# A change to a kernel

A Trainium2 kernel in Tile for eight cores. Each change is traced through the code before it is run; then its result is given, and at the end why.

## The inputs

From the reference program:

~~~python
D_MODEL = 2048
BATCH = 1
SEQ = 512
DEPTH = 1
N_MIXERS = 3
HEAD_DIM = 64
N_HEADS = D_MODEL // HEAD_DIM
N_KV = N_HEADS // 8
GQA_GROUP = N_HEADS // N_KV
Q_DIM = N_HEADS * HEAD_DIM
KV_DIM = N_KV * HEAD_DIM
ATTN_SCALE = HEAD_DIM ** -0.5
BLOCK = 128
SWA_WINDOW = 128
DIL_PATTERNS = ((128, 1), (512, 4), (2048, 16))
N_DIL = len(DIL_PATTERNS)
IDX_HEADS = 16
IDX_DIM = 64
TOPK_MAX = 256
D_FF = 256 * math.ceil(8 * D_MODEL / (3 * 256))
DEEPNORM_ALPHA = (2 * DEPTH) ** 0.25
DEEPNORM_BETA = (8 * DEPTH) ** -0.25
LN_EPS = 1e-5
A_IN = Q_DIM + 2 * KV_DIM
B_IN = N_DIL * (Q_DIM + 2 * KV_DIM)
C_SPLITS = (Q_DIM, Q_DIM + KV_DIM, Q_DIM + 2 * KV_DIM,
            Q_DIM + 2 * KV_DIM + IDX_HEADS * IDX_DIM,
            Q_DIM + 2 * KV_DIM + IDX_HEADS * IDX_DIM + IDX_DIM)
C_IN = C_SPLITS[-1] + IDX_HEADS
kernel_name = 'hybrid_swa_dilated_dsa_deepnorm'
_drawn_inputs = setup_float32
def setup_float32(seed: int = 0) -> dict:
    key = jax.random.key(0)
    ks = jax.random.split(key, 12)
    n_a, n_b, n_c = (_n_layers_of(m) for m in range(N_MIXERS))
    def nrm(k, shape, scale):
        return jax.random.normal(k, shape, jnp.float32) * scale
    out_scale = Q_DIM ** -0.5 * DEEPNORM_BETA
    return {
        'x': nrm(ks[0], (BATCH, SEQ, D_MODEL), 1.0),
        'a_w_in': nrm(ks[1], (n_a, D_MODEL, A_IN), D_MODEL ** -0.5),
        'a_sinks': nrm(ks[2], (n_a, N_HEADS), 0.5),
        'a_w_out': nrm(ks[3], (n_a, Q_DIM, D_MODEL), out_scale),
        'b_w_in': nrm(ks[4], (n_b, D_MODEL, B_IN), D_MODEL ** -0.5),
        'b_w_out': nrm(ks[5], (n_b, Q_DIM, D_MODEL), out_scale),
        'c_w_in': nrm(ks[6], (n_c, D_MODEL, C_IN), D_MODEL ** -0.5),
        'c_w_out': nrm(ks[7], (n_c, Q_DIM, D_MODEL), out_scale),
        'ln_g': 1.0 + nrm(ks[8], (DEPTH, 2, D_MODEL), 0.02),
        'ln_b': nrm(ks[9], (DEPTH, 2, D_MODEL), 0.02),
        'ffn_w_gate_up': nrm(ks[10], (DEPTH, D_MODEL, 2 * D_FF), D_MODEL ** -0.5),
        'ffn_w_down': nrm(ks[11], (DEPTH, D_FF, D_MODEL), D_FF ** -0.5 * DEEPNORM_BETA),
    }
def setup_float32(seed=0):
    import zlib
    import numpy as np
    out = dict(_drawn_inputs(seed))
    spreads = {}
    factors = {'a_sinks': 3.987}
    for name, (base, spread) in spreads.items():
        noise = np.random.default_rng([zlib.crc32(name.encode()), seed]).standard_normal(out[name].shape)
        drawn = base * np.exp(spread * noise) if base else spread * noise
        out[name] = __import__('jax').numpy.asarray(drawn.astype(out[name].dtype))
    for name, factor in factors.items():
        out[name] = (out[name] * factor).astype(out[name].dtype)
    return out
def setup_inputs():
    return {k: jnp.asarray(v).astype(jnp.bfloat16) for k, v in setup_float32(0).items()}
~~~

## The kernel

This version passes the check below.

~~~python
import numpy as np
import concourse.bass as bass
from concourse import mybir
BF = mybir.dt.bfloat16
F32 = mybir.dt.float32
A = mybir.AluOpType
F = mybir.ActivationFunctionType
AX = mybir.AxisListType
ALPHA = float(2.0 ** 0.25)
EPS = 1e-5
D = 2048
KC = 16
NQ = 4
ALL = [list(range(8))]
def input_shard_spec():
    eight = ("core_a", "core_b", "hbm")
    return {
        "a_sinks": (None, eight),
        "a_w_out": (None, None, eight),
        "ffn_w_down": (None, None, eight),
    }
def kernel(tc, ins, outs):
    with tc.manual_schedule():
        _body(tc, ins, outs)
def _body(tc, ins, outs):
    nc = tc.nc
    x, w_in, sinks = ins["x"], ins["a_w_in"], ins["a_sinks"]
    w_out, w_gu, w_dn = ins["a_w_out"], ins["ffn_w_gate_up"], ins["ffn_w_down"]
    ln_g, ln_b = ins["ln_g"], ins["ln_b"]
    out = outs[0]
    slopes_np = (2.0 ** (-8.0 * np.arange(1, 33) / 32)).astype(np.float32).reshape(8, 4)
    slopes_d = nc.inline_tensor(slopes_np, name="alibi_slopes")
    def bs(q):
        return slice(q * 128, (q + 1) * 128)
    def kp(ap):
        return ap.rearrange("(k p) c -> p k c", p=128)
    def after(inst, dep):
        tc.add_manual_dep(inst.ins, dep.ins.name, mybir.DependencyInfo(mybir.DependencyClass.Sync, mybir.DependencyReason.DATA), reason="load order")
    with (
        tc.sbuf_pool(name="w", bufs=1) as wp,
        tc.sbuf_pool(name="c", bufs=1) as cp,
        tc.sbuf_pool(name="t", bufs=2) as tp,
        tc.sbuf_pool(name="cc", bufs=1) as ccp,
        tc.psum_pool(name="ps", bufs=1) as pp,
    ):
        def ps(shape, dt, tag):
            return pp.tile(shape, dt, name="ps_" + tag, tag=tag, bufs={"tr": 2, "sc": 2, "mm": 3, "st": 1}[tag])
        oT = [ccp.tile([128, 8, 2, 128], BF, name=f"oT{q}") for q in range(NQ)]
        zT = ccp.tile([128, NQ, KC, 130], BF, name="zT")
        st = ccp.tile([128, NQ, 8, 2], F32, name="st")
        hTa = ccp.tile([128, 40, 512], BF, name="hTa")
        hT = [hTa[:, 8 * j:8 * j + 8, :] for j in range(5)]
        xT = hTa[:, 0:16, :]
        xs = [hTa[:, 16 + 4 * q:20 + 4 * q, :].rearrange("p a f -> p (a f)") for q in range(NQ)]
        hTt = ccp.tile([128, 8, 256], BF, name="hTt")
        st2 = ccp.tile([128, NQ, 8, 6], F32, name="st2")
        wkv = hTa[:, 36:40, :].rearrange("p a (s c) -> p (a s) c", s=4).rearrange("p (s k) c -> p s k c", k=2)
        yall = [oT[t][:].rearrange("p r c f -> p r (c f)") for t in range(NQ)]
        shared = [t[:] for t in oT] + [zT[:], st[:], hTa[:], hTt[:], st2[:]]
        with tc.collective(replica_groups=ALL, shared_outs=shared, sems=30) as cc:
            sems = list(cc.sems)
            def send(dst, src, pat, kind="repeat"):
                s = sems.pop(0)
                inc = cc.remote_dma_broadcast_einops(dst, src, remote_sem=s, **{kind: pat})
                cc.wait_inc(s, inc, acquire=[dst])
            def ld(o, i, eng=None):
                return (eng or nc.sync).dma_start(out=o, in_=i)
            front_cm = tc.sbuf_pool(name="front", bufs=1)
            fp = front_cm.__enter__()
            kvr = oT[3][:].rearrange("p r c f -> p (r c f)")[:, 0:1024].rearrange("p (k c) -> p k c", k=2)
            kvd = hTa[:, 32:36, :].rearrange("p a (s c) -> p (a s) c", s=4).rearrange("p (s k) c -> p s k c", k=2)
            wq = fp.tile([128, KC, 256], BF, name="wq")
            wo = fp.tile([128, KC, 256], BF, name="wo")
            wg = wp.tile([128, KC, 640], BF, name="wg")
            wu = wp.tile([128, KC, 640], BF, name="wu")
            wt = wp.tile([128, KC, 256], BF, name="wt")
            sp = nc.sync.partition_id()
            ld(kvr, w_in[0, bass.ds(sp * 256, 256), 2048:2560].rearrange("(k p) c -> p k c", p=128))
            ld(xs[0], x[0, 0:128, :])
            for i in range(4):
                ld(wq[:, 4 * i:4 * i + 4, :], kp(w_in[0, 512 * i:512 * i + 512, bass.ds(sp * 256, 256)]))
            for q in range(1, NQ):
                ld(xs[q], x[0, q * 128:(q + 1) * 128, :])
            for i in range(2):
                ld(wo[:, 8 * i:8 * i + 8, :], kp(w_out[0, 1024 * i:1024 * i + 1024, :]))
            ap_ = nc.scalar.partition_id()
            slope = cp.tile([128, 4], F32, name="slope")
            ld(slope[:], slopes_d[bass.ds(ap_, 1), :].rearrange("a h -> (a h)").partition_broadcast(128), nc.scalar)
            sk_b = cp.tile([128, 4], BF, name="sk_b")
            ld(sk_b[:], sinks[0, :].partition_broadcast(128), nc.scalar)
            gbr = cp.tile([36, 128], BF, name="gbr")
            ld(gbr[0:16, :], ln_g[0, 0, :].rearrange("(k p) -> k p", p=128), nc.scalar)
            ld(gbr[16:32, :], ln_b[0, 0, :].rearrange("(k p) -> k p", p=128), nc.scalar)
            ld(gbr[32:34, :], ln_g[0, 0, bass.ds(ap_ * 256, 256)].rearrange("(k p) -> k p", p=128), nc.scalar)
            ld(gbr[34:36, :], ln_b[0, 0, bass.ds(ap_ * 256, 256)].rearrange("(k p) -> k p", p=128), nc.scalar)
            ident_b = cp.tile([128, 128], BF, name="ident_b")
            nc.vector.memset(ident_b[:], 0.0)
            nc.gpsimd.affine_select(out=ident_b[:], in_=ident_b[:], compare_op=A.not_equal, fill=1.0, base=0, pattern=[[-1, 128]], channel_multiplier=1)
            ones_b = cp.tile([128, 2], BF, name="ones_b")
            nc.vector.memset(ones_b[:], 1.0)
            ones_f = cp.tile([128, 128], F32, name="ones_f")
            nc.vector.memset(ones_f[:], 1.0)
            mhalf = cp.tile([128, 2], F32, name="mhalf")
            nc.vector.memset(mhalf[:], -0.5)
            for kk in range(2):
                for part in range(2):
                    o = kvd[:, :, kk, part * 64:part * 64 + 64].rearrange("p (g b) c -> p g b c", b=2)
                    i = kvr[:, kk, part * 256:part * 256 + 256].rearrange("p (g c) -> p g c", g=4).unsqueeze(2).to_broadcast([128, 4, 2, 64])
                    nc.vector.tensor_copy(o, i)
            send(wkv, kvd, "R p S k c -> S p R k c", kind="rearrange")
            dm = cp.tile([128, 256], F32, name="dm")
            nc.gpsimd.iota(dm[:], pattern=[[1, 256]], base=-128, channel_multiplier=-1, allow_small_or_imprecise_dtypes=True)
            nc.gpsimd.affine_select(out=dm[:], in_=dm[:], compare_op=A.is_ge, fill=-1e30, base=128, pattern=[[-1, 256]], channel_multiplier=1)
            nc.gpsimd.affine_select(out=dm[:], in_=dm[:], compare_op=A.is_ge, fill=-1e30, base=-1, pattern=[[1, 256]], channel_multiplier=-1)
            bias = cp.tile([128, 4, 256], F32, name="bias")
            sink = cp.tile([128, 4], F32, name="sink")
            qT = cp.tile([128, 2, 512], BF, name="qT")
            kT = cp.tile([128, 512], BF, name="kT")
            vT = cp.tile([128, 512], BF, name="vT")
            v = cp.tile([128, NQ, 64], BF, name="v")
            def transposes(q):
                for hf in range(2):
                    p = ps([128, 8, 128], BF, "tr")
                    for k in range(8):
                        kk = hf * 8 + k
                        nc.tensor.transpose(p[:, k, :], xs[q][:, kk * 128:(kk + 1) * 128], ident_b[:])
                    if hf == 0:
                        nc.vector.tensor_copy(xT[:, 0:8, bs(q)], p[:])
                    else:
                        nc.scalar.copy(xT[:, 8:16, bs(q)], p[:])
            def qkv(q):
                p = ps([128, 2, 128], F32, "mm")
                for c in range(2):
                    for k in range(KC):
                        nc.tensor.matmul(p[:, c, :], lhsT=wq[:, k, c * 128:(c + 1) * 128], rhs=xT[:, k, bs(q)], start=(k == 0), stop=(k == KC - 1))
                nc.scalar.activation(out=qT[:, :, bs(q)], in_=p[:], func=F.Copy, scale=0.125)
                p = ps([128, 128], F32, "mm")
                for k in range(KC):
                    nc.tensor.matmul(p[:], lhsT=wkv[:, k // 2, k % 2, :], rhs=xT[:, k, bs(q)], start=(k == 0), stop=(k == KC - 1))
                nc.vector.tensor_copy(kT[0:64, bs(q)], p[0:64, :])
                nc.scalar.copy(kT[64:128, bs(q)], p[0:64, :])
                nc.vector.tensor_copy(vT[64:128, bs(q)], p[64:128, :])
            def vtrans(q):
                vp = ps([128, 64], BF, "tr")
                nc.tensor.transpose(vp[:], vT[64:128, bs(q)], ident_b[64:128, 64:128])
                nc.vector.tensor_copy(v[:, q, :], vp[:])
            att = {}
            def scores(n):
                k0 = 0 if n else 1
                W = (2 - k0) * 128
                ks = slice((n - 1 + k0) * 128, (n + 1) * 128)
                s_sb = tp.tile([128, 4, 256], F32, name="s_sb")
                m = tp.tile([128, 4], F32, name="m")
                den = tp.tile([128, 4], F32, name="den")
                nm = tp.tile([128, 4], F32, name="nm")
                es = tp.tile([128, 4], F32, name="es")
                r = tp.tile([128, 4], F32, name="r")
                pb = tp.tile([128, 4, 256], BF, name="pb")
                for pr in range(2):
                    for j in range(2):
                        h = pr * 2 + j
                        sp_ = ps([128, 256], F32, "sc")
                        nc.tensor.matmul(sp_[:, 0:W], lhsT=qT[64 * j:64 * j + 64, pr, bs(n)], rhs=kT[64 * j:64 * j + 64, ks], start=True, stop=True)
                        nc.vector.tensor_tensor_reduce(out=s_sb[:, h, 0:W], in0=sp_[:, 0:W], in1=bias[:, h, k0 * 128:256], scale=1.0,
                                                       scalar=sink[:, h:h + 1], op0=A.add, op1=A.max, accum_out=m[:, h:h + 1])
                        nc.vector.tensor_scalar(out=nm[:, h:h + 1], in0=m[:, h:h + 1], scalar1=-1.0, scalar2=None, op0=A.mult)
                        nc.scalar.activation(out=pb[:, h, 0:W], in_=s_sb[:, h, 0:W], func=F.Exp, bias=nm[:, h:h + 1], accum_out=den[:, h:h + 1])
                nc.vector.tensor_tensor(out=es[:], in0=sink[:], in1=m[:], op=A.subtract)
                nc.scalar.activation(out=es[:], in_=es[:], func=F.Exp)
                nc.vector.tensor_tensor(out=r[:], in0=den[:], in1=es[:], op=A.add)
                nc.vector.reciprocal(out=r[:], in_=r[:])
                for h in range(4):
                    nc.vector.tensor_scalar(out=pb[:, h, 0:W], in0=pb[:, h, 0:W], scalar1=r[:, h:h + 1], scalar2=None, op0=A.mult)
                att[n] = (pb, k0)
            def ptrans(n):
                pb, k0 = att[n]
                pt = tp.tile([128, 2, 4, 128], BF, name="pt")
                for kb in range(2 - k0):
                    pt_ps = ps([128, 4, 128], BF, "tr")
                    for h in range(4):
                        nc.tensor.transpose(pt_ps[:, h, :], pb[:, h, kb * 128:(kb + 1) * 128], ident_b[:])
                    if kb == 0:
                        nc.scalar.copy(pt[:, kb], pt_ps[:])
                    else:
                        nc.vector.tensor_copy(pt[:, kb], pt_ps[:])
                att[n] = (pt, k0)
            marks = {}
            def pv(n):
                pt, k0 = att[n]
                nk = 2 - k0
                o_ps = ps([128, 2, 128], F32, "st")
                for j in range(2):
                    for kb in range(nk):
                        nc.tensor.matmul(o_ps[64 * j:64 * j + 64, :, :], lhsT=v[:, n - nk + 1 + kb, :], rhs=pt[:, kb, j::2, :],
                                         start=(kb == 0), stop=(kb == nk - 1))
                oo = tp.tile([128, 2, 128], BF, name="oo")
                marks["o", n] = nc.scalar.copy(oo[:], o_ps[:])
                send(oT[n][:], oo[:], "R p c f -> S p R c f")
            xTo = cp.tile([128, 2, 512], BF, name="xTo")
            bc = cp.tile([128, NQ, 2, 128], F32, name="bc")
            ax1 = cp.tile([128, NQ, 2, 128], BF, name="ax1")
            zk = [cp.tile([128, 2, 128], BF, name=f"zk{q}") for q in range(NQ)]
            gbc = cp.tile([128, 36], F32, name="gbc")
            gba = cp.tile([128, 4], F32, name="gba")
            ident_f = cp.tile([128, 128], F32, name="ident_f")
            def outproj(q):
                p = ps([128, 2, 128], F32, "mm")
                for c in range(2):
                    for k in range(KC):
                        nc.tensor.matmul(p[:, c, :], lhsT=wo[:, k, c * 128:(c + 1) * 128], rhs=oT[q][:, k // 2, k % 2, :], start=(k == 0), stop=(k == KC - 1))
                z = zk[q]
                nc.vector.scalar_tensor_tensor(out=z[:], in0=xTo[:, :, bs(q)], scalar=ALPHA, in1=p[:], op0=A.mult, op1=A.add)
                zg = tp.tile([128, 2, 128], BF, name="zg")
                for c in range(2):
                    marks["z", q] = nc.vector.tensor_scalar(out=zg[:, c, :], in0=z[:, c, :], scalar1=gbc[:, 32 + c:33 + c], scalar2=None, op0=A.mult)
                send(zT[:, q, :, 0:128].rearrange("p (r c) f -> p r c f", c=2), zg[:], "R p c f -> S p R c f")
                z2 = tp.tile([128, 2, 128], BF, name="z2")
                nc.scalar.activation(out=z2[:], in_=z[:], func=F.Square)
                sps = ps([128, 2], F32, "st")
                for c in range(2):
                    nc.tensor.matmul(sps[:, 0:1], lhsT=z[:, c, :], rhs=ones_b[:, 0:1], start=(c == 0), stop=(c == 1))
                for c in range(2):
                    nc.tensor.matmul(sps[:, 1:2], lhsT=z2[:, c, :], rhs=ones_b[:, 0:1], start=(c == 0), stop=(c == 1))
                so = tp.tile([128, 2], F32, name="so")
                nc.vector.tensor_copy(so[:], sps[:])
                send(st[:, q], so[:], "R p f -> S p R f")
            def ln1(q):
                mv = tp.tile([128, 2], F32, name="mv")
                nc.vector.tensor_reduce(out=mv[:], in_=st[:, q].rearrange("p r f -> p f r"), axis=AX.X, op=A.add)
                nc.vector.tensor_scalar(out=mv[:], in0=mv[:], scalar1=1.0 / D, scalar2=None, op0=A.mult)
                t = tp.tile([128, 1], F32, name="t1")
                nc.vector.tensor_tensor(out=t[:], in0=mv[:, 0:1], in1=mv[:, 0:1], op=A.mult)
                rs = tp.tile([128, 1], F32, name="rs1")
                nc.vector.scalar_tensor_tensor(out=rs[:], in0=mv[:, 1:2], scalar=EPS, in1=t[:], op0=A.add, op1=A.subtract)
                nc.gpsimd.tensor_tensor(out=rs[:], in0=rs[:], in1=mhalf[:, 0:1], op=A.pow)
                dg = tp.tile([128, 2, 128], F32, name="dg")
                nc.vector.tensor_scalar(out=dg[:, 0, :], in0=ident_f[:], scalar1=mv[:, 0:1], scalar2=None, op0=A.mult)
                nc.vector.tensor_scalar(out=dg[:, 1, :], in0=ident_f[:], scalar1=rs[:], scalar2=None, op0=A.mult)
                p = ps([128, 2, 128], F32, "st")
                nc.tensor.matmul(p[:], lhsT=ones_f[:], rhs=dg[:], start=True, stop=True)
                nc.scalar.copy(bc[:, q], p[:])
            def resid(q):
                for c in range(2):
                    t2 = tp.tile([128, 128], F32, name="t2")
                    nc.gpsimd.tensor_tensor(out=t2[:], in0=zk[q][:, c, :], in1=bc[:, q, 0, :], op=A.subtract)
                    nc.gpsimd.tensor_tensor(out=t2[:], in0=t2[:], in1=bc[:, q, 1, :], op=A.mult)
                    nc.gpsimd.tensor_scalar(out=ax1[:, q, c, :], in0=t2[:], scalar1=gba[:, c:c + 1], scalar2=gba[:, 2 + c:3 + c], op0=A.mult, op1=A.add)
            csb = cp.tile([128, 12, 2], F32, name="csb")
            def up(w, j, i, hf, tag):
                p = ps([128, 258], F32, tag)
                n0 = 130 if hf == 0 else 128
                for qq in range(2):
                    q = hf * 2 + qq
                    N = 130 if q == 0 else 128
                    o0 = n0 if qq else 0
                    for k in range(KC):
                        nc.tensor.matmul(p[:, o0:o0 + N], lhsT=w[:, k, j * 128:(j + 1) * 128], rhs=zT[:, q, k, 0:N], start=(k == 0), stop=(k == KC - 1))
                if hf == 0:
                    nc.vector.tensor_scalar(out=csb[:, 2 * j + i, 0:1], in0=p[:, 128:129], scalar1=-1.0, scalar2=None, op0=A.mult)
                    nc.vector.tensor_copy(csb[:, 2 * j + i, 1:2], p[:, 129:130])
                    return bass.AP(tensor=p[:].tensor, offset=p[:].offset, ap=[p[:].ap[0], [130, 2], [1, 128]])
                return p[:, 0:256].rearrange("p (q t) -> p q t", t=128)
            def evac(j, pg, pu, mu, rstd, hout):
                vals = []
                for i, ps_ in ((0, pg), (1, pu)):
                    a = tp.tile([128, 256], F32, name=f"ev{i}")
                    av = a[:].rearrange("p (q t) -> p q t", t=128)
                    nc.vector.scalar_tensor_tensor(out=av, in0=mu, scalar=csb[:, 2 * j + i, 0:1], in1=ps_, op0=A.mult, op1=A.add)
                    nc.vector.tensor_tensor(out=av, in0=av, in1=rstd, op=A.mult)
                    vals.append(a)
                sg = tp.tile([128, 256], F32, name="sg")
                nc.scalar.activation(out=sg[:], in_=vals[0][:], func=F.Silu, bias=csb[:, 2 * j, 1:2])
                return nc.vector.scalar_tensor_tensor(out=hout, in0=vals[1][:], scalar=csb[:, 2 * j + 1, 1:2], in1=sg[:], op0=A.add, op1=A.mult)
            hjs = {}
            def evac_own(j, hf, pg, pu):
                if hf == 0:
                    hjs[j] = tp.tile([128, 512], BF, name="hj", bufs=3)
                marks["h", j] = evac(j, pg, pu, bc[:, 2 * hf:2 * hf + 2, 0, :], bc[:, 2 * hf:2 * hf + 2, 1, :], hjs[j][:, hf * 256:(hf + 1) * 256])
                if hf == 1:
                    send(hT[j], hjs[j][:], "R p f -> S p R f")
            transposes(0)
            nc.vector.tensor_copy(sink[:], sk_b[:])
            for h in range(4):
                nc.vector.tensor_scalar(out=bias[:, h, :], in0=dm[:], scalar1=slope[:, h:h + 1], scalar2=None, op0=A.mult)
            qkv(0)
            transposes(1)
            vtrans(0)
            scores(0)
            qkv(1)
            ptrans(0)
            transposes(2)
            vtrans(1)
            scores(1)
            pv(0)
            qkv(2)
            ptrans(1)
            transposes(3)
            vtrans(2)
            scores(2)
            pv(1)
            gb_ps = ps([128, 36], BF, "tr")
            nc.tensor.transpose(gb_ps[:], gbr[:], ident_b[0:36, 0:36])
            nc.vector.tensor_copy(gbc[:], gb_ps[:])
            nc.vector.tensor_scalar(out=gba[:], in0=gbc[:, 32:36], scalar1=ALPHA, scalar2=None, op0=A.mult)
            nc.vector.tensor_copy(ident_f[:], ident_b[:])
            nc.vector.tensor_copy(zT[:, 0, :, 128:130], gbc[:, 0:32].rearrange("p (t k) -> p k t", t=2))
            ld(xTo[:], xT[:, bass.ds(sp * 2, 2), :])
            l = ld(wg[:, :, 0:256], kp(w_gu[0, :, bass.ds(sp * 640, 256)]))
            after(l, marks["o", 0])
            qkv(3)
            ptrans(2)
            vtrans(3)
            scores(3)
            pv(2)
            l = ld(wu[:, :, 0:256], kp(w_gu[0, :, bass.ds(sp * 640 + 5632, 256)]))
            after(l, marks["o", 1])
            outproj(0)
            ptrans(3)
            outproj(1)
            pv(3)
            ln1(0)
            ln1(1)
            g0 = up(wg, 0, 0, 0, "mm")
            g1 = up(wg, 1, 0, 0, "mm")
            outproj(2)
            u0 = up(wu, 0, 1, 0, "sc")
            evac_own(0, 0, g0, u0)
            outproj(3)
            u1 = up(wu, 1, 1, 0, "sc")
            evac_own(1, 0, g1, u1)
            ln1(2)
            ln1(3)
            for w, o in ((wg, 0), (wu, 5632)):
                for kh in range(2):
                    l = ld(w[:, 8 * kh:8 * kh + 8, 256:640], kp(w_gu[0, 1024 * kh:1024 * kh + 1024, bass.ds(sp * 640 + (o + 256), 384)]))
                    after(l, marks["z", 3])
            for i in range(2):
                ld(wt[:, :, 128 * i:128 * i + 128], kp(w_gu[0, :, bass.ds((sp // 2) * 128 + (5120 + 5632 * i), 128)]))
            g2 = cp.tile([128, 256], BF, name="g2")
            ld(g2[:], ln_g[0, 1, bass.ds(sp * 256, 256)].partition_broadcast(128))
            b2 = cp.tile([128, 256], BF, name="b2")
            ld(b2[:], ln_b[0, 1, bass.ds(sp * 256, 256)].partition_broadcast(128))
            for j in range(2):
                g = up(wg, j, 0, 1, "mm")
                u = up(wu, j, 1, 1, "sc")
                evac_own(j, 1, g, u)
            front_cm.__exit__(None, None, None)
            with tc.sbuf_pool(name="back", bufs=1, reuse_waits="tile") as bp:
                wd = bp.tile([128, 44, 256], BF, name="wd")
                for i in range(4):
                    l = ld(wd[:, i * 11:(i + 1) * 11, :], kp(w_dn[0, i * 1408:(i + 1) * 1408, :]))
                    after(l, marks["h", 1])
                resid(0)
                resid(1)
                def own(j):
                    for hf in range(2):
                        tag = "mm" if hf == 0 else "sc"
                        g = up(wg, j, 0, hf, tag)
                        u = up(wu, j, 1, hf, tag)
                        evac_own(j, hf, g, u)
                own(2)
                resid(2)
                resid(3)
                ht = tp.tile([128, 256], BF, name="ht")
                thalf = nc.tensor.partition_id() % 2
                vhalf = nc.vector.partition_id() % 2
                pss = []
                for i in range(2):
                    p = ps([128, 258], F32, "mm")
                    for qq in range(2):
                        for k in range(KC):
                            nc.tensor.matmul(p[:, qq * 128:(qq + 1) * 128], lhsT=wt[:, k, i * 128:(i + 1) * 128],
                                             rhs=zT[:, bass.ds(thalf * 2 + qq, 1), k, 0:128], start=(k == 0), stop=(k == KC - 1))
                    for k in range(KC):
                        nc.tensor.matmul(p[:, 256:258], lhsT=wt[:, k, i * 128:(i + 1) * 128], rhs=zT[:, 0, k, 128:130], start=(k == 0), stop=(k == KC - 1))
                    nc.vector.tensor_scalar(out=csb[:, 10 + i, 0:1], in0=p[:, 256:257], scalar1=-1.0, scalar2=None, op0=A.mult)
                    nc.vector.tensor_copy(csb[:, 10 + i, 1:2], p[:, 257:258])
                    pss.append(p[:, 0:256].rearrange("p (q t) -> p q t", t=128))
                evac(5, pss[0], pss[1], bc[:, bass.ds(vhalf * 2, 2), 0, :], bc[:, bass.ds(vhalf * 2, 2), 1, :], ht[:])
                send(hTt[:], ht[:], "R p f -> S p R f")
                own(3)
                own(4)
                dps = {}
                def down(t, js, first, last):
                    if first:
                        dps[t] = ps([128, 256], F32, "tr" if t < 2 else "mm")
                    p = dps[t]
                    mms = []
                    for j in js:
                        if j == 5:
                            mms += [(hTt[:, 2 * i + t // 2, (t % 2) * 128:(t % 2) * 128 + 128], wd[:, 40 + i, :], p[:]) for i in range(4)]
                            mms += [(ax1[:, t, c, :], ident_b[:], p[:, c * 128:(c + 1) * 128]) for c in range(2)]
                        else:
                            mms += [(hT[j][:, r, bs(t)], wd[:, 5 * r + j, :], p[:]) for r in range(8)]
                    for i, (l_, r_, o_) in enumerate(mms):
                        nc.tensor.matmul(o_, lhsT=l_, rhs=r_, start=(first and i == 0), stop=(last and i == len(mms) - 1), skip_group_check=True)
                fin = {}
                def fin1(t):
                    s6 = tp.tile([128, 6], F32, name="s6")
                    nc.vector.bn_stats(out=s6[:], in_=dps[t][:])
                    send(st2[:, t], s6[:], "R p f -> S p R f")
                def fin2(t):
                    p = dps[t]
                    mv = tp.tile([128, 2], F32, name="mv2")
                    nc.vector.bn_aggr(out=mv[:], in_=st2[:, t].rearrange("p r f -> p (r f)"))
                    rs = tp.tile([128, 1], F32, name="rs2")
                    nc.vector.tensor_scalar(out=rs[:], in0=mv[:, 1:2], scalar1=EPS, scalar2=None, op0=A.add)
                    nc.gpsimd.tensor_tensor(out=rs[:], in0=rs[:], in1=mhalf[:, 0:1], op=A.pow)
                    y1 = tp.tile([128, 256], F32, name="y1")
                    nc.vector.scalar_tensor_tensor(out=y1[:], in0=p[:], scalar=mv[:, 0:1], in1=g2[:], op0=A.subtract, op1=A.mult)
                    y2 = tp.tile([128, 256], BF, name="y2")
                    nc.vector.scalar_tensor_tensor(out=y2[:], in0=y1[:], scalar=rs[:], in1=b2[:], op0=A.mult, op1=A.add)
                    send(yall[t], y2[:], "R p f -> S p R f")
                    nc.sync.dma_start(out=out[0, t * 128:(t + 1) * 128, :], in_=yall[t].rearrange("p r f -> p (r f)"))
                early = [0, 1, 2, 5, 3]
                down(0, early, True, False)
                down(1, early, True, False)
                down(0, [4], False, True)
                fin1(0)
                down(1, [4], False, True)
                fin1(1)
                fin2(0)
                down(2, early + [4], True, True)
                fin2(1)
                fin1(2)
                fin2(2)
                down(3, early + [4], True, True)
                fin1(3)
                fin2(3)
~~~

## The check

Each version is built for the chip and then run in the instruction-level simulator with its race detector on. The run must end, and the outputs must be finite and agree with the reference within bounds. A version can fail by a data race, a semaphore race, a deadlock, NaN or inf, wrong values, a read of memory that it has not written, or a refusal by the build. The simulator fills memory that was never written with NaN and refuses most reads of bytes that still belong to an earlier tile. Tile gives a tile its slot at its first write; tiles of one tag take their slots in the order in which the code first writes them, while other ready work may be reordered; a deadlock over slots is found when the kernel is built. The race detector takes semaphore waits and drains, with what follows from them, as order. Queue order serves between TensorE's matmuls and transposes, except in the row-tile case below; on another engine it does not order a compute instruction's write after an earlier compute instruction's read, whatever the distance. It also counts as data races, when nothing orders them, two engines on one PSUM bank and 32-partition quadrant, reads included; two matmuls from different row tiles of one tiling mode into one bank and quadrant; and two Pool instructions in which different Q7 cores both read or both write the same 16 partitions, the cores being counted from each operand's start partition. A wait on an engine's compute instruction covers its earlier compute instructions. Most reads of SBUF or PSUM bytes last written under another tensor's name are refused, padding included.

## Change 1, to the kernel above

~~~diff
--- before.py
+++ after.py
@@ -51,7 +51,6 @@
         hTa = ccp.tile([128, 40, 512], BF, name="hTa")
         hT = [hTa[:, 8 * j:8 * j + 8, :] for j in range(5)]
         xT = hTa[:, 0:16, :]
-        xs = [hTa[:, 16 + 4 * q:20 + 4 * q, :].rearrange("p a f -> p (a f)") for q in range(NQ)]
         hTt = ccp.tile([128, 8, 256], BF, name="hTt")
         st2 = ccp.tile([128, NQ, 8, 6], F32, name="st2")
         wkv = hTa[:, 36:40, :].rearrange("p a (s c) -> p (a s) c", s=4).rearrange("p (s k) c -> p s k c", k=2)
@@ -74,15 +73,19 @@
             wg = wp.tile([128, KC, 640], BF, name="wg")
             wu = wp.tile([128, KC, 640], BF, name="wu")
             wt = wp.tile([128, KC, 256], BF, name="wt")
+            xs = [wt[:, 8 * q:8 * q + 8, :].rearrange("p a f -> p (a f)") for q in range(2)]
+            xs += [hTa[:, 16 + 4 * q:20 + 4 * q, :].rearrange("p a f -> p (a f)") for q in range(2)]
+            ld(xs[0], x[0, 0:128, :])
             sp = nc.sync.partition_id()
             ld(kvr, w_in[0, bass.ds(sp * 256, 256), 2048:2560].rearrange("(k p) c -> p k c", p=128))
-            ld(xs[0], x[0, 0:128, :])
             for i in range(4):
                 ld(wq[:, 4 * i:4 * i + 4, :], kp(w_in[0, 512 * i:512 * i + 512, bass.ds(sp * 256, 256)]))
             for q in range(1, NQ):
                 ld(xs[q], x[0, q * 128:(q + 1) * 128, :])
             for i in range(2):
                 ld(wo[:, 8 * i:8 * i + 8, :], kp(w_out[0, 1024 * i:1024 * i + 1024, :]))
+            ld(wg[:, :, 0:256], kp(w_gu[0, :, bass.ds(sp * 640, 256)]))
+            ld(wu[:, :, 0:256], kp(w_gu[0, :, bass.ds(sp * 640 + 5632, 256)]))
             ap_ = nc.scalar.partition_id()
             slope = cp.tile([128, 4], F32, name="slope")
             ld(slope[:], slopes_d[bass.ds(ap_, 1), :].rearrange("a h -> (a h)").partition_broadcast(128), nc.scalar)
@@ -96,10 +99,8 @@
             ident_b = cp.tile([128, 128], BF, name="ident_b")
             nc.vector.memset(ident_b[:], 0.0)
             nc.gpsimd.affine_select(out=ident_b[:], in_=ident_b[:], compare_op=A.not_equal, fill=1.0, base=0, pattern=[[-1, 128]], channel_multiplier=1)
-            ones_b = cp.tile([128, 2], BF, name="ones_b")
+            ones_b = cp.tile([128, 128], BF, name="ones_b")
             nc.vector.memset(ones_b[:], 1.0)
-            ones_f = cp.tile([128, 128], F32, name="ones_f")
-            nc.vector.memset(ones_f[:], 1.0)
             mhalf = cp.tile([128, 2], F32, name="mhalf")
             nc.vector.memset(mhalf[:], -0.5)
             for kk in range(2):
@@ -109,14 +110,13 @@
                     nc.vector.tensor_copy(o, i)
             send(wkv, kvd, "R p S k c -> S p R k c", kind="rearrange")
             dm = cp.tile([128, 256], F32, name="dm")
-            nc.gpsimd.iota(dm[:], pattern=[[1, 256]], base=-128, channel_multiplier=-1, allow_small_or_imprecise_dtypes=True)
-            nc.gpsimd.affine_select(out=dm[:], in_=dm[:], compare_op=A.is_ge, fill=-1e30, base=128, pattern=[[-1, 256]], channel_multiplier=1)
-            nc.gpsimd.affine_select(out=dm[:], in_=dm[:], compare_op=A.is_ge, fill=-1e30, base=-1, pattern=[[1, 256]], channel_multiplier=-1)
+            nc.gpsimd.iota(dm[:], pattern=[[-1, 256]], base=128, channel_multiplier=1, allow_small_or_imprecise_dtypes=True)
+            nc.gpsimd.affine_select(out=dm[:], in_=dm[:], compare_op=A.is_ge, fill=1e30, base=128, pattern=[[-1, 256]], channel_multiplier=1)
+            nc.gpsimd.affine_select(out=dm[:], in_=dm[:], compare_op=A.is_ge, fill=1e30, base=-1, pattern=[[1, 256]], channel_multiplier=-1)
             bias = cp.tile([128, 4, 256], F32, name="bias")
             sink = cp.tile([128, 4], F32, name="sink")
             qT = cp.tile([128, 2, 512], BF, name="qT")
             kT = cp.tile([128, 512], BF, name="kT")
-            vT = cp.tile([128, 512], BF, name="vT")
             v = cp.tile([128, NQ, 64], BF, name="v")
             def transposes(q):
                 for hf in range(2):
@@ -133,39 +133,37 @@
                 for c in range(2):
                     for k in range(KC):
                         nc.tensor.matmul(p[:, c, :], lhsT=wq[:, k, c * 128:(c + 1) * 128], rhs=xT[:, k, bs(q)], start=(k == 0), stop=(k == KC - 1))
-                nc.scalar.activation(out=qT[:, :, bs(q)], in_=p[:], func=F.Copy, scale=0.125)
-                p = ps([128, 128], F32, "mm")
+                nc.scalar.activation(out=qT[:, :, bs(q)], in_=p[:], func=F.Copy, scale=-0.125)
+                p = ps([128, 192], F32, "mm")
                 for k in range(KC):
-                    nc.tensor.matmul(p[:], lhsT=wkv[:, k // 2, k % 2, :], rhs=xT[:, k, bs(q)], start=(k == 0), stop=(k == KC - 1))
-                nc.vector.tensor_copy(kT[0:64, bs(q)], p[0:64, :])
-                nc.scalar.copy(kT[64:128, bs(q)], p[0:64, :])
-                nc.vector.tensor_copy(vT[64:128, bs(q)], p[64:128, :])
-            def vtrans(q):
-                vp = ps([128, 64], BF, "tr")
-                nc.tensor.transpose(vp[:], vT[64:128, bs(q)], ident_b[64:128, 64:128])
-                nc.vector.tensor_copy(v[:, q, :], vp[:])
+                    kk = wkv[:, k // 2, k % 2, 0:64].unsqueeze(1).to_broadcast([128, 2, 64])
+                    nc.tensor.matmul(p[:, 0:128], lhsT=kk, rhs=xT[:, k, bs(q)], start=(k == 0), stop=(k == KC - 1))
+                for k in range(KC):
+                    nc.tensor.matmul(p[:, 128:192], lhsT=xT[:, k, bs(q)], rhs=wkv[:, k // 2, k % 2, 64:128], start=(k == 0), stop=(k == KC - 1))
+                nc.vector.tensor_copy(kT[:, bs(q)], p[:, 0:128])
+                nc.vector.tensor_copy(v[:, q, :], p[:, 128:192])
             att = {}
             def scores(n):
                 k0 = 0 if n else 1
                 W = (2 - k0) * 128
                 ks = slice((n - 1 + k0) * 128, (n + 1) * 128)
                 s_sb = tp.tile([128, 4, 256], F32, name="s_sb")
-                m = tp.tile([128, 4], F32, name="m")
+                nm = tp.tile([128, 4], F32, name="nm")
                 den = tp.tile([128, 4], F32, name="den")
-                nm = tp.tile([128, 4], F32, name="nm")
+                pb = tp.tile([128, 4, 256], BF, name="pb")
+                for h in range(4):
+                    j = h % 2
+                    sp_ = ps([128, 256], F32, "sc")
+                    nc.tensor.matmul(sp_[:, 0:W], lhsT=qT[64 * j:64 * j + 64, h // 2, bs(n)], rhs=kT[64 * j:64 * j + 64, ks], start=True, stop=True)
+                    nc.vector.tensor_tensor_reduce(out=s_sb[:, h, 0:W], in0=sp_[:, 0:W], in1=bias[:, h, k0 * 128:256], scale=1.0,
+                                                   scalar=sink[:, h:h + 1], op0=A.add, op1=A.min, accum_out=nm[:, h:h + 1])
+                    nc.scalar.activation(out=pb[:, h, 0:W], in_=s_sb[:, h, 0:W], func=F.Exp, scale=-1.0, bias=nm[:, h:h + 1], accum_out=den[:, h:h + 1])
+                att[n] = (pb, k0, W, nm, den)
+            def normalize(n):
+                pb, k0, W, nm, den = att[n]
                 es = tp.tile([128, 4], F32, name="es")
                 r = tp.tile([128, 4], F32, name="r")
-                pb = tp.tile([128, 4, 256], BF, name="pb")
-                for pr in range(2):
-                    for j in range(2):
-                        h = pr * 2 + j
-                        sp_ = ps([128, 256], F32, "sc")
-                        nc.tensor.matmul(sp_[:, 0:W], lhsT=qT[64 * j:64 * j + 64, pr, bs(n)], rhs=kT[64 * j:64 * j + 64, ks], start=True, stop=True)
-                        nc.vector.tensor_tensor_reduce(out=s_sb[:, h, 0:W], in0=sp_[:, 0:W], in1=bias[:, h, k0 * 128:256], scale=1.0,
-                                                       scalar=sink[:, h:h + 1], op0=A.add, op1=A.max, accum_out=m[:, h:h + 1])
-                        nc.vector.tensor_scalar(out=nm[:, h:h + 1], in0=m[:, h:h + 1], scalar1=-1.0, scalar2=None, op0=A.mult)
-                        nc.scalar.activation(out=pb[:, h, 0:W], in_=s_sb[:, h, 0:W], func=F.Exp, bias=nm[:, h:h + 1], accum_out=den[:, h:h + 1])
-                nc.vector.tensor_tensor(out=es[:], in0=sink[:], in1=m[:], op=A.subtract)
+                nc.vector.tensor_tensor(out=es[:], in0=nm[:], in1=sink[:], op=A.subtract)
                 nc.scalar.activation(out=es[:], in_=es[:], func=F.Exp)
                 nc.vector.tensor_tensor(out=r[:], in0=den[:], in1=es[:], op=A.add)
                 nc.vector.reciprocal(out=r[:], in_=r[:])
@@ -196,24 +194,25 @@
                 oo = tp.tile([128, 2, 128], BF, name="oo")
                 marks["o", n] = nc.scalar.copy(oo[:], o_ps[:])
                 send(oT[n][:], oo[:], "R p c f -> S p R c f")
-            xTo = cp.tile([128, 2, 512], BF, name="xTo")
+            vpid = nc.vector.partition_id()
             bc = cp.tile([128, NQ, 2, 128], F32, name="bc")
             ax1 = cp.tile([128, NQ, 2, 128], BF, name="ax1")
             zk = [cp.tile([128, 2, 128], BF, name=f"zk{q}") for q in range(NQ)]
             gbc = cp.tile([128, 36], F32, name="gbc")
             gba = cp.tile([128, 4], F32, name="gba")
-            ident_f = cp.tile([128, 128], F32, name="ident_f")
             def outproj(q):
                 p = ps([128, 2, 128], F32, "mm")
                 for c in range(2):
                     for k in range(KC):
                         nc.tensor.matmul(p[:, c, :], lhsT=wo[:, k, c * 128:(c + 1) * 128], rhs=oT[q][:, k // 2, k % 2, :], start=(k == 0), stop=(k == KC - 1))
                 z = zk[q]
-                nc.vector.scalar_tensor_tensor(out=z[:], in0=xTo[:, :, bs(q)], scalar=ALPHA, in1=p[:], op0=A.mult, op1=A.add)
+                nc.vector.scalar_tensor_tensor(out=z[:], in0=xT[:, bass.ds(vpid * 2, 2), bs(q)], scalar=ALPHA, in1=p[:], op0=A.mult, op1=A.add)
                 zg = tp.tile([128, 2, 128], BF, name="zg")
                 for c in range(2):
                     marks["z", q] = nc.vector.tensor_scalar(out=zg[:, c, :], in0=z[:, c, :], scalar1=gbc[:, 32 + c:33 + c], scalar2=None, op0=A.mult)
                 send(zT[:, q, :, 0:128].rearrange("p (r c) f -> p r c f", c=2), zg[:], "R p c f -> S p R c f")
+            def stats(q):
+                z = zk[q]
                 z2 = tp.tile([128, 2, 128], BF, name="z2")
                 nc.scalar.activation(out=z2[:], in_=z[:], func=F.Square)
                 sps = ps([128, 2], F32, "st")
@@ -232,12 +231,20 @@
                 nc.vector.tensor_tensor(out=t[:], in0=mv[:, 0:1], in1=mv[:, 0:1], op=A.mult)
                 rs = tp.tile([128, 1], F32, name="rs1")
                 nc.vector.scalar_tensor_tensor(out=rs[:], in0=mv[:, 1:2], scalar=EPS, in1=t[:], op0=A.add, op1=A.subtract)
-                nc.gpsimd.tensor_tensor(out=rs[:], in0=rs[:], in1=mhalf[:, 0:1], op=A.pow)
-                dg = tp.tile([128, 2, 128], F32, name="dg")
-                nc.vector.tensor_scalar(out=dg[:, 0, :], in0=ident_f[:], scalar1=mv[:, 0:1], scalar2=None, op0=A.mult)
-                nc.vector.tensor_scalar(out=dg[:, 1, :], in0=ident_f[:], scalar1=rs[:], scalar2=None, op0=A.mult)
+                nc.gpsimd.tensor_tensor(out=mv[:, 1:2], in0=rs[:], in1=mhalf[:, 0:1], op=A.pow)
+                hi = tp.tile([128, 2], BF, name="hi")
+                nc.vector.tensor_copy(hi[:], mv[:])
+                lo = tp.tile([128, 2], F32, name="lo")
+                nc.vector.tensor_tensor(out=lo[:], in0=mv[:], in1=hi[:], op=A.subtract)
+                hif = tp.tile([128, 2], F32, name="hif")
+                nc.vector.tensor_copy(hif[:], hi[:])
+                dg = tp.tile([128, 2, 2, 128], BF, name="dg")
+                for a, src in enumerate((hif, lo)):
+                    for i in range(2):
+                        nc.vector.tensor_scalar(out=dg[:, a, i, :], in0=ident_b[:], scalar1=src[:, i:i + 1], scalar2=None, op0=A.mult)
                 p = ps([128, 2, 128], F32, "st")
-                nc.tensor.matmul(p[:], lhsT=ones_f[:], rhs=dg[:], start=True, stop=True)
+                for a in range(2):
+                    nc.tensor.matmul(p[:], lhsT=ones_b[:], rhs=dg[:, a], start=(a == 0), stop=(a == 1))
                 nc.scalar.copy(bc[:, q], p[:])
             def resid(q):
                 for c in range(2):
@@ -279,53 +286,51 @@
                 if hf == 1:
                     send(hT[j], hjs[j][:], "R p f -> S p R f")
             transposes(0)
-            nc.vector.tensor_copy(sink[:], sk_b[:])
+            nc.vector.tensor_scalar(out=sink[:], in0=sk_b[:], scalar1=-1.0, scalar2=None, op0=A.mult)
             for h in range(4):
                 nc.vector.tensor_scalar(out=bias[:, h, :], in0=dm[:], scalar1=slope[:, h:h + 1], scalar2=None, op0=A.mult)
             qkv(0)
             transposes(1)
-            vtrans(0)
             scores(0)
             qkv(1)
+            normalize(0)
+            transposes(2)
+            scores(1)
             ptrans(0)
-            transposes(2)
-            vtrans(1)
-            scores(1)
+            qkv(2)
+            normalize(1)
             pv(0)
-            qkv(2)
+            transposes(3)
+            scores(2)
             ptrans(1)
-            transposes(3)
-            vtrans(2)
-            scores(2)
-            pv(1)
             gb_ps = ps([128, 36], BF, "tr")
             nc.tensor.transpose(gb_ps[:], gbr[:], ident_b[0:36, 0:36])
             nc.vector.tensor_copy(gbc[:], gb_ps[:])
             nc.vector.tensor_scalar(out=gba[:], in0=gbc[:, 32:36], scalar1=ALPHA, scalar2=None, op0=A.mult)
-            nc.vector.tensor_copy(ident_f[:], ident_b[:])
             nc.vector.tensor_copy(zT[:, 0, :, 128:130], gbc[:, 0:32].rearrange("p (t k) -> p k t", t=2))
-            ld(xTo[:], xT[:, bass.ds(sp * 2, 2), :])
-            l = ld(wg[:, :, 0:256], kp(w_gu[0, :, bass.ds(sp * 640, 256)]))
-            after(l, marks["o", 0])
             qkv(3)
+            normalize(2)
+            pv(1)
+            scores(3)
             ptrans(2)
-            vtrans(3)
-            scores(3)
+            outproj(0)
+            normalize(3)
             pv(2)
-            l = ld(wu[:, :, 0:256], kp(w_gu[0, :, bass.ds(sp * 640 + 5632, 256)]))
-            after(l, marks["o", 1])
-            outproj(0)
+            outproj(1)
             ptrans(3)
-            outproj(1)
+            stats(0)
             pv(3)
+            stats(1)
+            outproj(2)
             ln1(0)
+            g0 = up(wg, 0, 0, 0, "mm")
             ln1(1)
-            g0 = up(wg, 0, 0, 0, "mm")
+            stats(2)
+            outproj(3)
+            u0 = up(wu, 0, 1, 0, "sc")
+            stats(3)
+            evac_own(0, 0, g0, u0)
             g1 = up(wg, 1, 0, 0, "mm")
-            outproj(2)
-            u0 = up(wu, 0, 1, 0, "sc")
-            evac_own(0, 0, g0, u0)
-            outproj(3)
             u1 = up(wu, 1, 1, 0, "sc")
             evac_own(1, 0, g1, u1)
             ln1(2)
@@ -363,7 +368,7 @@
                 resid(3)
                 ht = tp.tile([128, 256], BF, name="ht")
                 thalf = nc.tensor.partition_id() % 2
-                vhalf = nc.vector.partition_id() % 2
+                vhalf = vpid % 2
                 pss = []
                 for i in range(2):
                     p = ps([128, 258], F32, "mm")
~~~

### Trace

1. The hunks in order.
 - xs[0] and xs[1] move from hTa into wt, while xs[2] and xs[3] sit in hTa rows 16:24. The load of xs[0] comes first, and the first 256 columns of wg and wu load early without `after`.
 - ones_b grows to [128,128] and ones_f goes.
 - dm changes sign, with fill 1e30. vT goes.
 - qkv: scale -0.125, one [128,192] PSUM tile of tag "mm", a broadcast stationary operand, and v computed directly. vtrans goes.
 - scores uses min and nm. normalize is split off.
 - xTo and ident_f go. z reads xT at `bass.ds(vpid * 2, 2)`. stats is split from outproj.
 - ln1 broadcasts through bf16 hi and lo parts.
 - The main sequence is reordered, and vhalf comes from vpid.

2. xs in wt. wt holds 16*256 = 4096 elements per partition. `wt[:, 8 * q:8 * q + 8, :]` gives 2048 elements, one x row, for q = 0 and q = 1, with no overlap. Could the later `ld(wt[:, :, 128 * i:128 * i + 128], ...)` overwrite x too early? It follows transposes(0) and transposes(1) in code and writes the same tile, so the tile's write-after-read dependency makes it wait. Its two loads cover all 256 columns before `lhsT=wt[...]`. Closed.

3. hTa rows. xT has 0:16, xs[2] 16:20, xs[3] 20:24, kvd 32:36 and wkv 36:40. Rows 24:32 are first written as hT[3] by the sends, and down reads them afterwards. No read meets unwritten bytes.

4. Early weight loads. wg and wu columns 0:256 have no earlier user, and the later loads touch 256:640. The removed `after` lines only delayed these loads; up reads the columns through the ordinary tile dependency.

5. Signs. dm = 128 + p - c. The conditions are unchanged: 128+p-c >= 0 and c-p-1 >= 0. At p = 0, c = 128 dm is 0; at p = 0, c = 1 it is 127; at c = 0 it is 1e30. Old dm was the negative of this. bias is slope*dm, at least about 4e27 where masked and finite. qT carries -1/8, so s_sb = -(s), and sink = -sk. The min gives nm = -max(s, sk). `scale=-1.0, bias=nm` gives exp(s - m), with masked entries 0. es = nm - sink = sk - m. The softmax agrees with the old one, and no inf arises.

6. qkv operands. `kk = wkv[..., 0:64].unsqueeze(1).to_broadcast([128, 2, 64])` has 128 columns, so the output is p[:, 0:128] with k in both partition halves; kT needs exactly that. The step-0 dim is a free dim; dim 0 still steps one partition row, which the Trainium skill's SBUF page requires. Does anything forbid step 0 in a stationary operand? The skill's fast weight load page allows column steps from -1023 to 1024 elements. The step between repeated blocks lies in that range, though whether the builder wants a flat operand is not printed. The v matmul is lhsT xT [128,128], rhs [128,64], out [128,64]: tokens by head dim, as vtrans used to deliver.

7. The bank of that tile: 192*4 = 768 bytes, one bank. The k group ends at k = 15 before the v group's start, whose `first_mm` clears bits and not data, as the skill's PSUM page states. The k values stay. Both copies are VectorE, so no second reader collides, and they follow the matmuls by dependency.

8. Slots of tp, bufs 2. pb(2) in scores(2) takes pb(0)'s slot; ptrans(0) precedes it. pb(3) follows ptrans(1). nm(2) and den(2) follow normalize(0). pt(2) in ptrans(2) follows pv(0), and pt(3) follows pv(1). `att[n] = (pb, k0)` remains at the end of normalize, so ptrans unpacks two values; each ptrans(n) comes after normalize(n). No slot cycle.

9. PSUM tags. "mm" late: outproj(2), g0, outproj(3), g1 with three slots; g1 takes outproj(2)'s, already read by z. "sc": u0, u1, with u0 read in evac_own(0,0) before the later loop needs the slot. "st", one slot: sps0, o3, sps1, ln0, ln1, sps2, sps3, ln2, ln3, each read out in code before the next. "tr" loses vtrans only. In scores, four tiles alternate over two slots, so each slot keeps j = 0 or j = 1, and VectorE's read separates its users.

10. Cross-core progress. outproj(0) needs every core's pv(0), outproj(1) pv(1), outproj(2) pv(2) and outproj(3) pv(3); all are earlier in every core's program. ln1(0) needs stats(0), and ln1(1) needs stats(1), earlier likewise. ln1(2) and ln1(3) follow stats(3). Sends: 1+4+4+4+5+1+4+4 = 27 of 30 semaphores, each with its own. No ring of waits.

11. The xT read. z(q) reads hTa rows 2*core to 2*core+1, up to outproj(3); xTo used to shield this. Can a peer's hT[0] land while z(3) still reads? A peer sends hT[0] after evac_own(0, 1), whose up with hf = 1 reads zT[:, 3]. That needs `send(zT[:, q, ...])` from all cores, and each sends zg, which reads z. zg therefore waits on z(3), and the wait covers z(0..2). The chain z(3), zg, send, peer's wait, up, evac, send hT[0] is closed. hT[1] comes later still. hT[2] meets xs[2..3], read in transposes(2) and transposes(3), and hT[4] meets wkv, read in qkv(3); both precede the same chain. The slice holds features 256*core on, as xTo did; the largest offset is 14+2 = 16, in bounds. A dynamic VectorE slice is legal in form, as bc with vhalf shows by its operand shape.

12. ln1. Pool writes mv[:, 1:2] from rs; VectorE reads of mv, the t and rs lines, precede, and rs depends on them. hi is bf16(mv), lo = mv - hi, and hif is an fp32 scalar. dg[:, 0] is exact in bf16; dg[:, 1] rounds lo, leaving about 2^-17 relative. Two matmuls of 256 columns accumulate with start at a = 0 and stop at a = 1. ones_b is memset whole. Mean lands in bc 0 and rstd in bc 1, as before. Precision is ample.

13. Space. Gone: xTo 2048, vT 1024, ones_f 512 and ident_f 512 bytes per partition. Added: 252 for ones_b and a few tiny tiles; dg stays 1024. Usage shrinks.

14. Weighing. No fault is met. The riskiest new access is z's late read of xT under hT[0]'s bytes, closed by the zg send that every peer's second-half up awaits. What remains open is only the builder's view of the broadcast stationary operand. The forecast is a pass.

Verdict before the run: it passes the check (chance of passing: 83 in 100).

### Result

The version was refused by the build.

~~~text
AssertionError: matmul: the stationary operand (lhsT) lowers to [[20480, 128], [0, 2], [1, 64]], which must be a [K, M] pattern with exactly one free dimension (got 3 dims including the partition dim); slice or rearrange lhsT so its free dims merge (the compiler back end: "RHS AP can only have one free dimension")
~~~

## Trying a fix

The build stops at the k projection in qkv. `wkv[:, k // 2, k % 2, 0:64].unsqueeze(1).to_broadcast([128, 2, 64])` lowers to the printed stationary pattern: partition pair [20480, 128], whose step is the 40 * 512 elements of hTa; repeat pair [0, 2]; and [1, 64] for the k columns. Step 0 cannot merge with the 64 contiguous elements, so two free dims remain where one is required. The new kk line set it off; step 6 of the trace left exactly this question open. A repair must still put k on PSUM partitions 0:64 and 64:128, for the single kT copy. Two accumulation groups with the plain 64-column slice do that, as pv does with `o_ps[64 * j:64 * j + 64, :, :]`. The other changed operands, `xT[:, k, bs(q)]` and `ones_b[:]`, have one free dim each.

~~~diff
--- before.py
+++ after.py
@@ -136,7 +136,7 @@
                 nc.scalar.activation(out=qT[:, :, bs(q)], in_=p[:], func=F.Copy, scale=-0.125)
                 p = ps([128, 192], F32, "mm")
-                for k in range(KC):
-                    kk = wkv[:, k // 2, k % 2, 0:64].unsqueeze(1).to_broadcast([128, 2, 64])
-                    nc.tensor.matmul(p[:, 0:128], lhsT=kk, rhs=xT[:, k, bs(q)], start=(k == 0), stop=(k == KC - 1))
+                for j in range(2):
+                    for k in range(KC):
+                        nc.tensor.matmul(p[64 * j:64 * j + 64, 0:128], lhsT=wkv[:, k // 2, k % 2, 0:64], rhs=xT[:, k, bs(q)], start=(k == 0), stop=(k == KC - 1))
                 for k in range(KC):
                     nc.tensor.matmul(p[:, 128:192], lhsT=xT[:, k, bs(q)], rhs=wkv[:, k // 2, k % 2, 64:128], start=(k == 0), stop=(k == KC - 1))
~~~

Each k operand now lowers to [20480, 128], [1, 64]. The two groups write different quadrants with all 128 contraction rows, so no row tiles clash; both end before the v group clears the bank's bits, and their data stays. Tiles, slots and bytes are unchanged; each qkv gains 16 matmuls. The remaining risk is a fault that the build refusal hid, chiefly the dynamic xT read or the reordered slots. The ordering traced for both holds, so a pass is likely. Chance of passing: 84 in 100.

The patched version passed the check.

The run confirms the cause: the plain 64-column slices are accepted and the whole check passes, though the patched version was not run on a chip. The patch cures the fault, keeps the change and adds no ordering. It gives up the single 128-column k group for two, 32 matmuls per `qkv` where there were 16. Another place is the copy into `kT`, which before the change filled both halves from `p[0:64, :]`.

## Why change 1 failed

The deciding rule is that a stationary operand may have only one free dimension; it comes from the message, which quotes the compiler back end. Before the change, `lhsT=wkv[:, k // 2, k % 2, :]` was one contiguous run of k and v columns, and k was duplicated only afterwards, by the two copies into `kT`.

On a chip. The build refuses this version, so no program exists and nothing reaches a chip.

The trace in hindsight. Step 6 went wrong. It wrote down the right operand and asked "Does anything forbid step 0 in a stationary operand?", then leaned on the fast weight load's column-step range, which concerns when that mode applies, not how many free dimensions are allowed. It left the flat-operand question open, and step 14 still forecast a pass.

The printed code gave the warning: every other `lhsT` in the kernel has one free run, such as `wq[:, k, c * 128:(c + 1) * 128]`, while a split free pattern appears on a moving operand, `rhs=pt[:, kb, j::2, :]`. Lowering `kk` by hand to its step and count pairs would have shown that they do not merge. `pv` already showed the legal form, one matmul group for each half of the output partitions.

Steps 10 and 11 hold on recount: 27 sends, and a wait that covers z(0..2).

To carry over. When a change gives a matmul a new stationary operand, write out its step and count pairs and check that the free dimensions merge into one; a broadcast of a block of more than one element leaves two.
